# A change to a kernel

A Trainium2 kernel in raw Bass. Each change is traced through the code before it is run; then its result is given, and at the end why.

## The inputs

From the reference program:

~~~python
D_MODEL = 1024
BATCH = 1
SEQ = 512
DEPTH = 2
HEAD_DIM = 64
A_HEADS = 8
A_KV_HEADS = 2
B_HEADS = 8
B_KV_HEADS = 2
IDX_HEADS = 8
IDX_DIM = 64
WINDOW = 128
BLOCK = 128
TOPK_MAX = 256
ROPE_THETA = 10000.0
D_FF = ((-(-8 * D_MODEL // 3)) + 255) // 256 * 256
ALPHA = (2.0 * DEPTH) ** 0.25
BETA = (8.0 * DEPTH) ** -0.25
A_Q = A_HEADS * HEAD_DIM
A_KV = A_KV_HEADS * HEAD_DIM
B_Q = B_HEADS * HEAD_DIM
B_KV = B_KV_HEADS * HEAD_DIM
I_Q = IDX_HEADS * IDX_DIM
I_K = IDX_DIM
I_W = IDX_HEADS
_PIECES = [A_Q, A_KV, A_KV, B_Q, B_KV, B_KV, I_Q, I_K]
SPLITS = [int(v) for v in np.cumsum(_PIECES)]
D_IN = SPLITS[-1] + I_W
kernel_name = "hybrid_swa_sink_dsa_deepnorm_adaln"
_drawn_inputs = setup_inputs
def setup_inputs(seed: int = 0) -> dict:
    key = jax.random.key(seed)
    ks = jax.random.split(key, 20)
    f32 = jnp.float32
    nrm = lambda k, shape, s: jax.random.normal(k, shape, f32) * s
    x = nrm(ks[0], (BATCH, SEQ, D_MODEL), 1.0)
    c = nrm(ks[1], (BATCH, D_MODEL), 1.0)
    offset = jax.random.randint(ks[2], (BATCH, 1), 0, 1024, dtype=jnp.int32)
    positions = offset + jnp.arange(SEQ, dtype=jnp.int32)[None, :]
    w_ada = nrm(ks[3], (DEPTH, D_MODEL, 6 * D_MODEL), 0.5 * D_MODEL ** -0.5)
    b_ada = nrm(ks[4], (DEPTH, 6 * D_MODEL), 0.01)
    col_scale = np.ones((D_IN,), np.float32)
    col_scale[SPLITS[1]:SPLITS[2]] = BETA
    col_scale[SPLITS[4]:SPLITS[5]] = BETA
    w_in = nrm(ks[5], (DEPTH, D_MODEL, D_IN), D_MODEL ** -0.5) * jnp.asarray(col_scale)
    attn_sinks = nrm(ks[6], (DEPTH, A_HEADS), 1.0)
    g_a = 1.0 + nrm(ks[7], (DEPTH, A_Q), 0.02)
    g_b = 1.0 + nrm(ks[8], (DEPTH, B_Q), 0.02)
    w_o = nrm(ks[9], (DEPTH, A_Q + B_Q, D_MODEL), BETA * (A_Q + B_Q) ** -0.5)
    ln1_g = 1.0 + nrm(ks[10], (DEPTH, D_MODEL), 0.02)
    ln1_b = nrm(ks[11], (DEPTH, D_MODEL), 0.02)
    w_gate = nrm(ks[12], (DEPTH, D_MODEL, D_FF), D_MODEL ** -0.5)
    w_up = nrm(ks[13], (DEPTH, D_MODEL, D_FF), D_MODEL ** -0.5)
    w_down = nrm(ks[14], (DEPTH, D_FF, D_MODEL), BETA * D_FF ** -0.5)
    ln2_g = 1.0 + nrm(ks[15], (DEPTH, D_MODEL), 0.02)
    ln2_b = nrm(ks[16], (DEPTH, D_MODEL), 0.02)
    return {"x": x, "c": c, "positions": positions, "w_ada": w_ada, "b_ada": b_ada,
            "w_in": w_in, "attn_sinks": attn_sinks, "g_a": g_a, "g_b": g_b, "w_o": w_o,
            "ln1_g": ln1_g, "ln1_b": ln1_b, "w_gate": w_gate, "w_up": w_up, "w_down": w_down,
            "ln2_g": ln2_g, "ln2_b": ln2_b}
def setup_inputs(seed=0):
    import zlib
    import numpy as np
    out = dict(_drawn_inputs(seed))
    spreads = {}
    factors = {'attn_sinks': 4.013, 'g_a': 6.032, 'g_b': 5.72}
    for name, (base, spread) in spreads.items():
        noise = np.random.default_rng([zlib.crc32(name.encode()), seed]).standard_normal(out[name].shape)
        drawn = base * np.exp(spread * noise) if base else spread * noise
        out[name] = __import__('jax').numpy.asarray(drawn.astype(out[name].dtype))
    for name, factor in factors.items():
        out[name] = (out[name] * factor).astype(out[name].dtype)
    return out
~~~

## The kernel

This version passes the check below. Parts that the changes do not touch are left out, as marked.

~~~python
from contextlib import ExitStack
import numpy as np
import concourse.bass as bass
from concourse import mybir
F32 = mybir.dt.float32
F32R = mybir.dt.float32r
I32 = mybir.dt.int32
ALU = mybir.AluOpType
ACT = mybir.ActivationFunctionType
P = 128
D_MODEL, SEQ, DEPTH = 1024, 512, 2
HD = 64
HEADS = 8
KV_HEADS = 2
PAIRS = HEADS // KV_HEADS
TOPK = min(256, SEQ // 4)
D_FF = ((-(-8 * D_MODEL // 3)) + 255) // 256 * 256
ALPHA = (2.0 * DEPTH) ** 0.25
LN_EPS, RMS_EPS = 1e-5, 1e-6
ROPE_THETA = 10000.0
T = SEQ // P
KD = D_MODEL // P
HALF = D_MODEL // 2
FC = D_FF // P
FG = (12, FC - 12)
PW = 1024
CW = (512, 328, 512, 256, 512)
CK = (2, 2, 2, 4, 2)
CP = tuple(KD // k for k in CK)
C0P = tuple(sum(CP[:c]) for c in range(5))
WO_P = sum(CP)
GU_P = (WO_P + 8, WO_P + 8 + 2 * FG[0] + FG[0])
DN_P = (GU_P[0] + 2 * FG[0], GU_P[1] + 2 * FG[1])
NP = DN_P[1] + FG[1]
RING = 4
assert NP % RING == 0 and NP == 92 and D_MODEL == 1024 and SEQ == 512
PHASES = [(C0P[c], CP[c]) for c in range(5)] + [(WO_P, 4), (WO_P + 4, 4)]
for _g in range(2):
    PHASES += [(DN_P[_g], FG[_g] // 2), (DN_P[_g] + FG[_g] // 2, FG[_g] // 2)]
WO0, WO1, DN00, DN01, DN10, DN11 = range(5, 11)
BANKS = {0: 0, 1: 4, 2: 0, 3: 0, WO0: 0, WO1: 4, DN00: 0, DN01: 4, DN10: 4, DN11: 0}
GU_BANK = (4, 0)
UNITS = [("A", t) for t in range(T)] + [("B", 0), ("B", 1), ("B", 3), ("B", 2)]
IDX_TILES = (3, 2, 1)
WO0_ORDER = (0, 3, 1, 2)
SC_AT = (None, 0, 256, 640)
# ... lines 47 to 53 stand in the diff
LAG_NORM, LAG_ROOT, LAG_SCALE, LAG_Y, LAG_SPLIT = 6, 7, 8, 11, 12
QB_FRONT = 3
QB_STEPS = (None,) * QB_FRONT + (1,) + tuple(4 + 5 * n // 2 for n in range((T - 1) * CP[4]))
ROPE_AT = tuple(QB_STEPS[CP[4] * t + CP[4] - 1] + 2 for t in range(T))
QB_AT = (9, 21, 30, 45)
ASIDE_AT = (12, 18, 24, 30, 42, 46, 50, 54, 64, 65, 66, 67)
ASIDE_FROM = 3 * KD + 4
WO_AT = (42, 47, 52, 57)
GATE_AT = 63
GAIN_AT = (39, 44, 49, 54, 58, 60, 62, 64)
AFFINE_AT = (4, 8, 18, 28)
EARLY_ROUNDS = 2
INDEX_ROUNDS = 3
ROUNDS_AT = {1: [5 * n // 2 for n in range(TOPK // 8 - EARLY_ROUNDS)],
             2: [8, 12, 16, 19, 24, 26, 29] + [39, 41, 43, 46, 48, 50, 52],
             3: [1 + 13 * n // 4 for n in range(TOPK // 8 - EARLY_ROUNDS - INDEX_ROUNDS)]}
ROUND_TILES = {i: [t for t in IDX_TILES if i in ROUNDS_AT[t]] for i in range(64)}
MASKS_AT = {36: (1,), 41: (3,), 54: (2,)}
SH1, SC1, SH2, SC2, GT1, GT2 = range(6)
ADA_ORDER = ((0, SH1), (0, SC1), (0, SH2), (0, SC2), (0, GT1), (1, SH1), (1, SC1), (1, SH2), (1, SC2),
             (0, GT2), (1, GT1), (1, GT2))
ADA_COLUMNS = 8
SUM_FIRST = ((1, 3, 5, 7), (8, 9, 10))
VECTOR_FIRST = ((0, 2, 4, 6), (11, 12, 13, 14, 15))
MOD_WIDE = 64
TAKEN = -3.3e38
CUT = -3.1e38
NEG = -1.0e38
def keys_of(unit):
    kind, t = unit
    lo = max(t - 1, 0) * P if kind == "A" else 0
    return lo, (t + 1) * P
def build_trunk(nc, x, c_col, positions, inv_freq, weights, w_ada, b_ada, b_gate, ln_col, ln_row, sinks, g_col, out):
    with ExitStack() as ctx:
        def sb(name, shape, dt=F32, on=ctx):
            return on.enter_context(nc.sbuf_tensor(name, shape, dt))
        def sem(name):
            return ctx.enter_context(nc.semaphore(name))
        bank = [ctx.enter_context(nc.psum_tensor(f"bank{i}", [P, 512], F32)) for i in range(8)]
        w_raw = sb("w_raw", [P, RING, PW])
        w_hi = sb("w_hi", [P, RING, PW], F32R)
        w_lo = sb("w_lo", [P, RING, PW], F32R)
        xs = sb("xs", [P, T, D_MODEL])
        hT_hi = sb("hT_hi", [P, KD, SEQ], F32R)
        hT_lo = sb("hT_lo", [P, KD, SEQ], F32R)
        scratch = sb("scratch", [P, PW])
        ada_w = sb("ada_w", [P, RING, PW])
        ada_acc = sb("ada_acc", [P, 2, PW])
        gt_row = sb("gt_row", [P, D_MODEL])
        g_row = sb("g_row", [P, D_MODEL])
        b_row = sb("b_row", [P, D_MODEL])
# ... lines 105 to 107 left out
        cos_t = sb("cos_t", [P, T, HD])
        sin_t = sb("sin_t", [P, T, HD])
# ... lines 110 to 129 left out
        with ExitStack() as att:
            pq = sb("pq", [P, 2, T, 512], on=att)
            pk = sb("pk", [P, T, 256], on=att)
            v_b = sb("v_b", [P, T, P + HD], on=att)
            v_a = sb("v_a", [P, T, P + HD], on=att)
            wi = sb("wi", [P, T, HEADS], on=att)
            qT = sb("qT", [P, 2, PAIRS, SEQ], on=att)
            kiT = sb("kiT", [P, SEQ], on=att)
            kT = sb("kT", [P, 2, KV_HEADS, SEQ], on=att)
            scores = sb("scores", [P, SC_W], on=att)
            pT = sb("pT", [P, PT_RING, 512], on=att)
        prob = pq[:, 1]
        y = pk[:].rearrange("p t n -> p (t n)").rearrange("p (b n) -> p b n", b=2)
        angles = pq[:, 1, 0:2]
        queries = qT[:].rearrange("p a b s -> p (a b s)")
        keys = kT[:].rearrange("p a b s -> p (a b s)")
# ... lines 146 to 179 left out
        proj_evac = sem("proj_evac")
# ... lines 181 to 191 left out
        qk_ready = sem("qk_ready")
# ... lines 193 to 195 left out
        scored = sem("scored")
        masked = sem("masked")
# ... lines 198 to 227 left out
        rope_angle = sem("rope_angle")
        rope_table = sem("rope_table")
        def acc_of(g):
            return g % 2 if g < 5 else int(g not in (9, 11))
        def converted(l, p):
            return l * NP + p + 1
        def used(l, p):
            return RING + l * NP + p + 1
        def gained(p):
            l, j = p // NP, (p % NP - WO_P) % 4
            return [(slice(kk * 512, (kk + 1) * 512), gcol[:, l, j // 2, (2 * j + kk) % 4:(2 * j + kk) % 4 + 1])
                    for kk in range(2)]
        def slot(l, p):
            return (l * NP + p) % RING
        def place(q, t):
            return WO0_ORDER.index(t) if q == WO0 else t
        def wait_phase(eng, l, q, t):
            if place(q, t) < T - 1:
                eng.wait_ge(tile_done, l * 33 + 3 * q + place(q, t) + 1)
            else:
                eng.wait_ge(piece_used, used(l, PHASES[q][0] + PHASES[q][1] - 1))
        def dve_chunks(stage, t):
            return 0 if stage > 0 and t < 2 else 4
        def scaled_dve(stage, t):
            return t + 1 if stage == 0 else T + 2 * (stage - 1) + max(t - 1, 0)
        def h_part(stage, t):
            return gt_row if stage == 0 and t % 2 else scratch
        def parts_free(eng, stage, t):
            back = 2 if stage == 0 else 1
            if stage > 0 or t >= back:
                eng.wait_ge(h_hi, at_tile(stage, t) - back)
                eng.wait_ge(h_lo, at_tile(stage, t) - back)
        def at_tile(stage, t):
            return T * stage + t + 1
        def at_chunk(l, c, t):
            return 20 * l + 4 * c + t + 1
        def at_evac(l, c, t):
            return at_chunk(l, c, t) - T
        def at_roped(l, c, t):
            return (12 * l if c % 2 == 0 else 8 * l) + 4 * (c // 2) + t + 1
        def at_head(l, u, h):
            return 64 * l + 8 * u + h + 1
        def at_unit(l, u):
            return 8 * l + u + 1
        def at_z(l, q, t):
            return 24 * l + 4 * (q - WO0) + t + 1
        def rs_index(l, r):
            return 16 * l + r
        def qk_bank(c, t):
            return {0: 4 + t, 2: (4, 6, 7, 4)[t], 4: 2}[c]
        def index_bank(h):
            return bank[4 + (h + 2) % 4]
# ... lines 280 to 286 stand in the diff
        def wait_pT(eng, l, u, h):
            flat = [(a, b) for a in range(8) for b in range(HEADS) if (a, b) <= (u, h)]
            n_dve = sum(on_dve(a, b) for a, b in flat)
            if on_dve(u, h):
                eng.wait_ge(pT_dve, l * dve_heads + n_dve)
            else:
                eng.wait_ge(pT_act, l * (64 - dve_heads) + len(flat) - n_dve)
        def back(u, h, n):
            i = 8 * u + h - n
            return None if i < 0 else (i // 8, i % 8)
        def rope_views(c, t):
            heads = (8, 4, 8, 2, 8)[c]
            v = pk[:, t, 0:heads * HD] if c in (1, 3) else pq[:, (c // 2) % 2, t, :]
            parts = scratch if c % 2 == 0 else gt_row
            return heads, [a.rearrange("p (h d) -> p h d", h=heads)
                           for a in (v, parts[:, 0:heads * HD], parts[:, 512:512 + heads * HD])]
        def rotate(engine, c, t, src=None):
            heads, (v, a, b) = rope_views(c, t)
            if src is not None:
                v = src[:].rearrange("p (h d) -> p h d", h=heads)
            def over_heads(table):
                return table[:, t, :].unsqueeze(1).to_broadcast([P, heads, HD])
            halves = [x.rearrange("p h (two n) -> p h two n", two=2) for x in (v, b, over_heads(sin_t))]
            engine.tensor_tensor(halves[1], halves[0][:, :, ::-1, :], halves[2], ALU.mult)
            return engine.tensor_tensor(a, v, over_heads(cos_t), ALU.mult)
        def rotate_sum(engine, c, t):
            _, (v, a, b) = rope_views(c, t)
            return engine.tensor_tensor(v, a, b, ALU.add)
        block = ctx.enter_context(nc.Block())
        @block.sync
        def _(sp):
            for n in range(2 * KD):
                sp.dma_start(first_ada[n], w_ada[n // KD, n % KD]).then_inc(ada_first_in[n], 16)
            def load_x(t):
                sp.dma_start(xs[:, t, :], x[t]).then_inc(x_in[t], 16)
            def load_w(s):
                sp.dma_start(w_raw[:, s, :], weights[s]).then_inc(raw_in[s], 16)
            load_x(0)
            load_w(0)
            load_w(1)
            load_x(1)
            load_w(2)
            load_x(2)
            load_w(3)
            load_x(3)
            with sp.Fori(1, DEPTH * NP // RING) as i:
                for s in range(RING):
                    sp.wait_ge(lo_ready, i * RING + (s - RING + 1))
                    sp.dma_start(w_raw[:, s, :], weights[i * RING + s]).then_inc(raw_in[s], 16)
            for t in range(T):
                for half in range(2):
                    sp.wait_ge(out_ready, 2 * t + half + 1)
                    cols = slice(half * HALF, (half + 1) * HALF)
# ... lines 340 to 342 left out
        def _(pool):
# ... lines 344 to 357 left out
            def rope(l, c, t):
                pool.wait_ge(proj_evac, at_evac(l, c, t))
# ... lines 360 to 366 left out
            def rope_keys(l, t):
                pool.wait_ge(proj_evac, at_evac(l, 3, t))
# ... lines 369 to 384 left out
            def affine(stage, t):
                pool.wait_ge(row_in, 32 * stage)
                pool.wait_ge(x_transposed, at_tile(stage, t))
                for half in range(2):
                    cols = slice(half * HALF, (half + 1) * HALF)
# ... lines 390 to 392 left out
                for half in range(2):
                    cols = slice(half * HALF, (half + 1) * HALF)
# ... lines 395 to 422 left out
            for l in range(DEPTH):
# ... lines 424 to 432 left out
                for g in range(KV_HEADS):
                    other = slice((1 - g) * HD, (2 - g) * HD)
                    nc.gpsimd.memset(kT[other, :, g, :], 0.0).then_inc(keys_zeroed, 1)
# ... lines 436 to 476 left out
        def _(pe):
# ... lines 478 to 528 left out
            def accumulate(l, q, j0, j1, a_hi, a_lo, nk, width, wait_tile, wait_rows=None):
                p0, n = PHASES[q]
                for j in range(j0, j1):
# ... lines 532 to 535 left out
                    for t in range(T):
                        if j == 0:
                            wait_tile(t)
                        rows = slice(t * P, (t + 1) * P)
                        for kk in range(nk):
                            k = j * nk + kk
                            cols = slice(kk * width, (kk + 1) * width)
# ... lines 543 to 547 left out
                        elif j == n - 1:
                            m.then_inc(tile_done, 1)
            def finish_tile(l, q, t, a_hi, a_lo, wait_tile):
                p0, n = PHASES[q]
                rows = slice(t * P, (t + 1) * P)
                if n == 4:
                    wait_tile(t)
                for j in range(n - 4, n):
# ... lines 556 to 558 left out
                    for kk in range(2):
                        k = 2 * j + kk
                        cols = slice(kk * 512, (kk + 1) * 512)
# ... lines 562 to 567 left out
            def project_first(l):
                p0, n = PHASES[0]
                def block(t, j):
# ... lines 571 to 577 left out
                    rows = slice(t * P, (t + 1) * P)
                    for kk in range(CK[0]):
                        k = j * CK[0] + kk
                        cols = slice(kk * CW[0], (kk + 1) * CW[0])
# ... lines 582 to 585 left out
                    elif j == n - 1:
# ... lines 587 to 622 left out
            def project(l, c, j0, j1):
                def wait_tile(t):
# ... lines 625 to 627 left out
                    else:
                        if l == 0:
                            pe.wait_ge(rotated, at_roped(l, 0, t))
                        else:
                            pe.wait_ge(proj_evac, at_evac(l, 0, t))
                accumulate(l, c, j0, j1, hT_hi, hT_lo, CK[c], CW[c], wait_tile)
            def finish_queries(l, t):
                p0, n = PHASES[2]
                rows = slice(t * P, (t + 1) * P)
                for j in range(2, n):
# ... lines 638 to 640 left out
                    for kk in range(CK[2]):
                        k = j * CK[2] + kk
                        cols = slice(kk * CW[2], (kk + 1) * CW[2])
# ... lines 644 to 649 left out
            def project_keys(l, j, tiles):
                p = PHASES[3][0] + j
                s = slot(l, p)
                for t in tiles:
                    if t == 0:
                        wait_piece(l, p)
                    if j == 0:
                        pe.wait_ge(proj_evac, at_evac(l, 2, t))
                    rows = slice(t * P, (t + 1) * P)
                    for kk in range(CK[3]):
                        k = j * CK[3] + kk
                        cols = slice(kk * CW[3], (kk + 1) * CW[3])
                        m = split_product(bank[BANKS[3] + t][:, 0:CW[3]], hT_hi[:, k, rows], hT_lo[:, k, rows],
                                          w_hi[:, s, cols], w_lo[:, s, cols], k == 0, k == KD - 1)
                    if t == T - 1:
                        m.then_inc(piece_used, 1)
                    elif j == CP[3] - 1:
                        m.then_inc(tile_done, 1)
            def wait_bank2(l, before):
                kind, n = before
                if kind == "y":
                    pe.wait_ge(yT_hi, at_unit(l, n))
                    pe.wait_ge(yT_lo, at_unit(l, n))
                elif kind == "qb":
                    pe.wait_ge(qk_ready, at_chunk(l, 4, n))
                else:
                    pe.wait_ge(proj_evac, at_evac(l, 3, T - 1))
                    if l == 0:
                        pe.wait_ge(mod_taken, 3)
            def transpose_q(l, c, t, before=None):
                pe.wait_ge(roped, at_roped(l, c, t))
                if c == 0:
                    pe.wait_ge(proj_evac, at_evac(l, 1, t))
                elif c == 2:
                    pe.wait_ge(idx_acc, 24 * (l + 1))
                    if t == T - 1:
                        pe.wait_ge(qk_ready, at_chunk(l, 2, 0))
                else:
                    wait_bank2(l, before)
                for j in range(4):
                    m = pe.transpose(bank[qk_bank(c, t)][:, j * P:(j + 1) * P],
                                     pq[:, (c // 2) % 2, t, j * P:(j + 1) * P], ident[:])
                m.then_inc(qk_transposed, 1)
            def transpose_keys(l, c, t):
                pe.wait_ge(keys_roped, at_roped(l, c, t))
                if t == 0:
                    if c == 1:
                        pe.wait_ge(qk_ready, at_chunk(l, 0, 1))
                    else:
                        pe.wait_ge(proj_evac, at_evac(l, 3, 0))
                for j, b in enumerate((4, 5) if c == 1 else (0,)):
                    m = pe.transpose(bank[b][:, t * P:(t + 1) * P], pk[:, t, j * P:(j + 1) * P], ident[:])
                m.then_inc(qk_transposed, 1)
            def index_scores(l, i, h0, h1):
                t = IDX_TILES[i]
                for h in range(h0, h1):
                    n = 24 * l + 8 * i + h
                    if i == 0 and h < 3:
                        pe.wait_ge(qk_ready, at_chunk(l, 1, 0))
                    elif i == 0 and h == 3:
                        pe.wait_ge(qk_ready, at_chunk(l, 1, T - 1))
                    else:
                        pe.wait_ge(idx_acc, n - 3)
                    g = 64 * (h % 2)
                    pe.matmul(index_bank(h)[:, 0:(t + 1) * P], qT[g:g + HD, 0, h // 2, t * P:(t + 1) * P],
                              kiT[g:g + HD, 0:(t + 1) * P], start=True, stop=True).then_inc(idx_scored, 1)
            def head_scores(l, u, h):
                kind, t = UNITS[u]
                lo, hi = keys_of(UNITS[u])
                n = 8 * u + h
# ... lines 720 to 736 stand in the diff
                if before := back(u, h, 2):
                    wait_pT(pe, l, *before)
                n = 8 * u + h
                for b in range((hi - lo) // P):
                    m = pe.transpose(bank[6 + h % 2][:, b * P:(b + 1) * P],
                                     prob[:, n % P_RING, b * P:(b + 1) * P], ident[:])
                m.then_inc(p_transposed, 1)
            def head_values(l, u, h):
                kind, t = UNITS[u]
                lo, hi = keys_of(UNITS[u])
                wait_pT(pe, l, u, h)
                if h == 0:
                    if u >= 2:
                        pe.wait_ge(y_ready, at_unit(l, u - 2))
                    else:
                        pe.wait_ge(proj_evac, at_evac(l, 3, T - 1))
                v = v_a if kind == "A" else v_b
                g = 64 * (h % 2)
                nb = (hi - lo) // P
                w = P if h < HEADS - 1 else HD
                for b in range(nb):
                    m = pe.matmul(bank[u % 2][:, h * HD:h * HD + w], pT[:, h % PT_RING, b * P:(b + 1) * P],
                                  v[:, lo // P + b, g:g + w], start=b == 0, stop=b == nb - 1)
                m.then_inc(av_done, 1)
            def transpose_y(l, u, before):
                pe.wait_ge(y_ready, at_unit(l, u))
                wait_bank2(l, before)
                for j in range(4):
                    m = pe.transpose(bank[2][:, j * P:(j + 1) * P], y[:, u % 2, j * P:(j + 1) * P], ident[:])
                m.then_inc(y_transposed, 1)
            def project_qb(l, t, j):
                p = PHASES[4][0] + j
                if t == 0:
                    wait_piece(l, p)
                if j == 0 and t > 0:
                    pe.wait_ge(proj_evac, at_evac(l, 4, t - 1))
                rows = slice(t * P, (t + 1) * P)
                s = slot(l, p)
                for kk in range(CK[4]):
                    k = j * CK[4] + kk
                    cols = slice(kk * CW[4], (kk + 1) * CW[4])
                    m = split_product(bank[QB_BANK][:], hT_hi[:, k, rows], hT_lo[:, k, rows],
                                      w_hi[:, s, cols], w_lo[:, s, cols], k == 0, k == KD - 1)
                if t == T - 1:
                    m.then_inc(piece_used, 1)
                elif j == CP[4] - 1:
                    m.then_inc(tile_done, 1)
            def out_first(l, t):
                p0, n = PHASES[WO0]
                pe.wait_ge(yT_lo, at_unit(l, UNITS.index(("B", t))))
                if t < 2:
                    pe.wait_ge(y_squared, at_unit(l, 6 + t))
                elif t == 3:
                    pe.wait_ge(masked, at_head(l, 7, 7))
                rows = slice(t * P, (t + 1) * P)
                for j in range(n):
                    if t == WO0_ORDER[0]:
                        wait_piece(l, p0 + j)
                    s = slot(l, p0 + j)
                    for kk in range(2):
                        k = 2 * j + kk
                        cols = slice(kk * 512, (kk + 1) * 512)
                        m = split_product(bank[t][:], hT_hi[:, k, rows], hT_lo[:, k, rows],
                                          w_hi[:, s, cols], w_lo[:, s, cols], k == 0, k == KD - 1)
                    if t == WO0_ORDER[-1]:
                        m.then_inc(piece_used, 1)
                if t != WO0_ORDER[-1]:
                    m.then_inc(tile_done, 1)
# ... lines 805 to 811 stand in the diff
                    if i in QB_STEPS:
                        project_qb(l, QB_STEPS.index(i) // CP[4], QB_STEPS.index(i) % CP[4])
                    if 0 <= i - LAG_V < 64:
                        head_values(l, (i - LAG_V) // 8, (i - LAG_V) % 8)
                    if i == 64 + LAG_V:
                        pe.wait_ge(masked, at_head(l, 7, 7))
                        spread_gate(l, 0, 4)
                    if i - 64 - LAG_V in (0, 1):
                        out_first(l, WO0_ORDER[i - 64 - LAG_V])
                    if i in QB_AT:
                        transpose_q(l, 4, QB_AT.index(i), in_bank2)
                        in_bank2 = ("qb", QB_AT.index(i))
                    if (i - LAG_Y) % 8 == 7 and i > LAG_Y:
                        transpose_y(l, (i - LAG_Y) // 8, in_bank2)
                        in_bank2 = ("y", (i - LAG_Y) // 8)
            def gate_up(l, g):
                s0 = slot(l, GU_P[g])
                b0 = GU_BANK[g]
                def wait_turn(j, i):
                    pe.wait_ge(hi_ready, i * 4 + converted(l, GU_P[g] + j))
                    pe.wait_ge(lo_ready, i * 4 + converted(l, GU_P[g] + j))
                    pe.wait_ge(gate_read if j % 2 == 0 else gu_ready, i * 2 + (gu_before(l, g) + j // 2 + 1))
                def product(j, cols):
                    s = (s0 + j) % RING
                    for k in range(KD):
                        w = slice(k * P, (k + 1) * P)
                        m = split_product(bank[b0 + j][:, cols], w_hi[:, s, w], w_lo[:, s, w],
                                          hT_hi[:, k, cols], hT_lo[:, k, cols], k == 0, k == KD - 1)
                    return m
                def reduce_ada(i):
                    pe.wait_ge(ada_used, i * KD + 5 * KD)
                    for k in range(KD):
                        m = pe.matmul(bank[3][:, k:k + 1], ada_acc[:, 1, k * P:(k + 1) * P], ones[:, 0:1],
                                      start=True, stop=True)
                    m.then_inc(mod_reduced, 1)
                if g == 0:
                    for half in range(2):
                        pe.wait_ge(h_lo, at_tile(2 * l + 1, 2 * half + 1))
                        for j in range(4):
                            if half == 0:
                                wait_turn(j, 0)
                                pe.wait_ge(z_done, at_z(l, WO1, j))
                            m = product(j, slice(half * 256, (half + 1) * 256))
                            if half == 1:
                                m.then_inc(piece_used, 1)
                            elif j == 1:
                                transpose_x(2 * l + 1, T - 1, 0)
                else:
                    pe.wait_ge(z_done, at_z(l, DN00, T - 1))
                with_ada = (l, g) == (0, 0)
                for i0, i1 in ((1, 5), (5, 6)) if with_ada else ((1 - g, FG[g] // 2),):
                    with pe.Fori(i0, i1) as i:
                        for j in range(4):
                            wait_turn(j, i)
                            product(j, slice(0, SEQ)).then_inc(piece_used, 1)
                        if with_ada and i1 == 5:
                            reduce_ada(i)
            def down(l, g, half):
# ... lines 870 to 874 left out
                def wait_tile(t):
# ... lines 876 to 879 left out
                    elif q == DN00 and t == T - 1:
                        pe.wait_ge(mod_taken, ADA_COLUMNS)
                    elif q in (DN01, DN11) and t == 0:
# ... lines 883 to 885 left out
                    elif q == DN10:
# ... lines 887 to 911 left out
            for l in range(DEPTH):
# ... lines 913 to 932 left out
                if l == 0:
                    pe.wait_ge(proj_evac, at_evac(l, 3, 2))
# ... lines 935 to 939 left out
                def wait_wo1(t):
                    if t == 0:
                        pe.wait_ge(gt_taken, 2 * l + 1)
                        pe.wait_ge(masked, at_head(l, 7, 7))
# ... lines 944 to 948 left out
                pe.wait_ge(masked, at_head(l, 7, 7))
# ... lines 950 to 965 left out
        def _(act):
# ... lines 967 to 977 left out
            def build_h(stage, t, b0, upto):
# ... lines 979 to 984 left out
                elif t == 0 and stage > 0:
# ... lines 986 to 998 left out
            def evacuate(l, c, t):
                wait_phase(act, l, c, t)
                src = bank[QB_BANK if c == 4 else BANKS[c] + t]
                if c in (0, 2, 4):
                    if l > 0 and c == 0:
                        act.wait_ge(qk_transposed, at_chunk(l - 1, 4, t))
                    elif l > 0 and c == 2:
                        act.wait_ge(p_transposed, 64 * l)
                    nc.scalar.activation(pq[:, (c // 2) % 2, t, :], src[:], ACT.Copy).then_inc(proj_evac, 1)
                elif c == 1:
                    if l > 0:
                        act.wait_ge(qk_transposed, at_chunk(l - 1, 3, t))
                    for d in range(2):
                        nc.scalar.activation(pk[:, t, d * HD:(d + 1) * HD], src[:, 0:HD], ACT.Copy)
                    nc.scalar.activation(pk[:, t, P:2 * P], src[:, HD:HD + P], ACT.Copy)
                    nc.scalar.activation(v_b[:, t, 0:P], src[:, HD + P:HD + 2 * P], ACT.Copy)
                    nc.scalar.activation(v_b[:, t, P:P + HD], src[:, HD + P:2 * HD + P], ACT.Copy)
                    nc.scalar.activation(wi[:, t, :], src[:, HD + 2 * P:HD + 2 * P + HEADS], ACT.Copy,
                                         scale=HEADS ** -0.5 * HD ** -0.5).then_inc(proj_evac, 1)
                else:
                    act.wait_ge(qk_transposed, at_chunk(l, 1, t))
                    nc.scalar.activation(pk[:, t, 0:P], src[:, 0:P], ACT.Copy)
                    nc.scalar.activation(v_a[:, t, 0:P], src[:, P:2 * P], ACT.Copy)
                    nc.scalar.activation(v_a[:, t, P:P + HD], src[:, P:P + HD], ACT.Copy).then_inc(proj_evac, 1)
            def copy_q(l, c, t):
                act.wait_ge(qk_transposed, at_chunk(l, c, t))
                if c == 4 and t == 0:
                    act.wait_ge(idx_scored, 24 * (l + 1))
                nc.scalar.activation(qT[:, (c // 2) % 2, :, t * P:(t + 1) * P],
                                     bank[qk_bank(c, t)][:].rearrange("p (j s) -> p j s", j=4), ACT.Copy)\
                    .then_inc(qk_ready, 1)
            def copy_keys(l, c):
                act.wait_ge(qk_transposed, at_chunk(l, c, T - 1))
                if c == 1:
                    nc.scalar.activation(kiT[:], bank[4][:], ACT.Copy).then_inc(qk_ready, 1)
                for g in range(KV_HEADS):
                    half = slice(g * HD, (g + 1) * HD)
                    nc.scalar.activation(kT[half, c // 2, g, :], bank[5 if c == 1 else 0][half, :], ACT.Copy)\
                        .then_inc(qk_ready, 1 if (c, g) == (1, 0) else 2)
# ... lines 1038 to 1041 left out
            def exponential(l, u, h):
                lo, hi = keys_of(UNITS[u])
                n = 8 * u + h
                act.wait_ge(masked, at_head(l, u, h))
                p = prob[:, n % P_RING, 0:hi - lo]
                nc.scalar.activation(p, p, ACT.Exp, scale=-1.0, bias=nmax[:, u % 2, h:h + 1],
                                     accum_out=rowsum[:, u % 2, h:h + 1]).then_inc(probs, 1)
            def copy_p(l, u, h):
                lo, hi = keys_of(UNITS[u])
                act.wait_ge(p_transposed, at_head(l, u, h))
                if before := back(u, h, PT_RING):
                    act.wait_ge(av_done, at_head(l, *before))
                nc.scalar.activation(pT[:, h % PT_RING, 0:hi - lo], bank[6 + h % 2][:, 0:hi - lo], ACT.Copy)\
# ... lines 1055 to 1068 left out
            def split_y(l, u):
                kind, t = UNITS[u]
# ... lines 1071 to 1074 left out
            def attention(l):
                for i in range(64 + LAG_SPLIT):
# ... lines 1077 to 1080 left out
                    if i < 64:
                        exponential(l, i // 8, i % 8)
                        u, h = i // 8, i % 8
                        if h == 7 and UNITS[u][0] == "A":
# ... lines 1085 to 1131 left out
            for l in range(DEPTH):
# ... lines 1133 to 1145 left out
                for n in range(6):
# ... lines 1147 to 1150 left out
                    elif n <= T:
# ... lines 1152 to 1182 left out
        def _(dve):
# ... lines 1184 to 1206 left out
            def first_vector(g):
                for i, n in enumerate(VECTOR_FIRST[g]):
# ... lines 1209 to 1212 left out
                    for half in range(2):
                        cols = slice(half * HALF, (half + 1) * HALF)
# ... lines 1215 to 1226 left out
            def ada_piece(n, k, g):
                dve.wait_ge(ada_in[n % RING], 16 * ((n - 2 * KD) // RING + 1))
                acc = ada_acc[:, acc_of(g), :]
                if k == 0:
                    if g == 11:
                        dve.wait_ge(gt_spread, 2)
                    elif g >= 2:
# ... lines 1234 to 1256 left out
            def take_gate(l, which, b):
                dve.wait_ge(gate_in[which], 16 * (l + 1))
                dve.wait_ge(gt_spread, 2 * l + which + 1)
                for half in range(2):
                    cols = slice(half * HALF, (half + 1) * HALF)
# ... lines 1262 to 1274 left out
            def split_h(stage, t):
                dve.wait_ge(h_hi, at_tile(stage, t))
                cols = slice(t * P, (t + 1) * P)
                nc.vector.tensor_tensor(hT_lo[:, :, cols], h_part(stage, t)[:].rearrange("p (k s) -> p k s", k=KD),
                                        hT_hi[:, :, cols].bitcast(F32), ALU.subtract).then_inc(h_lo, 1)
            def rope(l, c, t):
                dve.wait_ge(proj_evac, at_evac(l, c, t))
# ... lines 1282 to 1286 left out
                wait_phase(dve, 0, 0, t)
                if t == 0:
                    dve.wait_ge(h_hi, at_tile(0, T - 1))
                    dve.wait_ge(h_lo, at_tile(0, T - 1))
                else:
                    dve.wait_ge(roped, at_roped(0, 0, t) - 1)
                rotate(nc.vector, 0, t, bank[BANKS[0] + t]).then_inc(rotated, 1)
                dve.wait_ge(rotated, at_roped(0, 0, t))
                rotate_sum(nc.vector, 0, t).then_inc(roped, 1)
            def add_index_head(l, i, h):
                t = IDX_TILES[i]
                w = (t + 1) * P
                n = 24 * l + 8 * i + h
                dve.wait_ge(relu_done, n + 1)
                part = index_bank(h)[:, 0:w]
                sc = scores[:, SC_AT[t]:SC_AT[t] + w]
                weight = wi[:, t, h:h + 1]
                if h == 0:
                    nc.vector.tensor_scalar(sc, part, weight, None, ALU.mult).then_inc(idx_acc, 1)
                else:
                    nc.vector.scalar_tensor_tensor(out=sc, in0=part, scalar=weight, in1=sc, op0=ALU.mult, op1=ALU.add)\
                        .then_inc(idx_acc, 1)
                dve.wait_ge(idx_acc, n + 1)
                if h == HEADS - 1:
                    own = scores[:, SC_AT[t] + t * P:SC_AT[t] + w]
                    step(nc.vector.tensor_tensor(own, own, band[:, P:2 * P], ALU.add))
                    top_step[t] = steps[0]
            def top_max(t):
                sc = scores[:, SC_AT[t]:SC_AT[t] + (t + 1) * P]
                dve.wait_ge(dve_step, top_step[t])
                nc.vector.max(top8[:, t, :], sc).then_inc(dve_step, 1)
                steps[0] += 1
                top_step[t] = steps[0]
            def top_replace(t):
                sc = scores[:, SC_AT[t]:SC_AT[t] + (t + 1) * P]
                dve.wait_ge(dve_step, top_step[t])
                nc.vector.match_replace(out=sc, in_to_replace=top8[:, t, :], in_values=sc, imm_value=TAKEN)\
                    .then_inc(dve_step, 1)
                steps[0] += 1
                top_step[t] = steps[0]
            def top_rounds(r0, r1):
                for r in range(r0, r1):
                    for t in IDX_TILES:
                        top_max(t)
                    for t in IDX_TILES:
                        top_replace(t)
            def top_mask(t):
                sc = scores[:, SC_AT[t]:SC_AT[t] + (t + 1) * P]
                dve.wait_ge(dve_step, top_step[t])
                step(nc.vector.tensor_scalar(sc, sc, CUT, NEG, ALU.is_gt, ALU.mult))
            def mask_scores(l, u, h):
# ... lines 1338 to 1344 stand in the diff
                    dve.wait_ge(qk_transposed, at_chunk(l, 2, T - 1))
                if h == 0 and u >= 2:
                    dve.wait_ge(probs, at_head(l, u - 2, 7))
                if kind == "A":
                    mask = band[:] if t > 0 else band[:, P:2 * P]
                    start = nsink[:, l, h:h + 1]
# ... lines 1351 to 1357 stand in the diff
                lo, hi = keys_of(UNITS[u])
                dve.wait_ge(p_transposed, at_head(l, u, h))
                if before := back(u, h, PT_RING):
                    dve.wait_ge(av_done, at_head(l, *before))
                nc.vector.tensor_copy(pT[:, h % PT_RING, 0:hi - lo], bank[6 + h % 2][:, 0:hi - lo]).then_inc(pT_dve, 1)
            def sink_difference(l, u):
                dve.wait_ge(masked, at_head(l, u, 7))
                nc.vector.tensor_tensor(es[:, u % 2, :], nmax[:, u % 2, :], nsink[:, l, :], ALU.subtract)\
                    .then_inc(sink_diff, 1)
            def norm_y(l, u):
                kind, t = UNITS[u]
                b = u % 2
                dve.wait_ge(probs, at_head(l, u, 7))
                total = rowsum[:, b, :]
                if kind == "A":
                    dve.wait_ge(sink_exp, 4 * l + u + 1)
                    step(nc.vector.tensor_tensor(es[:, b, :], rowsum[:, b, :], es[:, b, :], ALU.add))
                    total = es[:, b, :]
                step(nc.vector.reciprocal(recip[:, b, :], total))
                dve.wait_ge(av_done, at_head(l, u, 7))
                if u >= 2:
                    dve.wait_ge(y_transposed, at_unit(l, u - 2))
                nc.vector.tensor_tensor(y[:, b, :].rearrange("p (h d) -> p h d", h=HEADS),
                                        bank[b][:].rearrange("p (h d) -> p h d", h=HEADS),
                                        recip[:, b, :].unsqueeze(2).to_broadcast([P, HEADS, HD]), ALU.mult)\
                    .then_inc(y_normed, 1)
            def ask_root(l, u):
                n = rs_index(l, u)
                dve.wait_ge(y_squared, at_unit(l, u))
                nc.vector.tensor_scalar(rs_in[:, n:n + 1], mean_sq[:, u % 2, :], RMS_EPS, None, ALU.add)\
                    .then_inc(rs_asked, 1)
            def split_y(l, u):
                kind, t = UNITS[u]
                k0 = 0 if kind == "A" else 4
                dve.wait_ge(yT_hi, at_unit(l, u))
                cols = slice(t * P, (t + 1) * P)
                nc.vector.tensor_tensor(hT_lo[:, k0:k0 + 4, cols], bank[2][:].rearrange("p (k s) -> p k s", k=4),
                                        hT_hi[:, k0:k0 + 4, cols].bitcast(F32), ALU.subtract).then_inc(yT_lo, 1)
            def residual(l, q, t, first):
                half = (q - WO0) % 2
                cols = slice(half * HALF, (half + 1) * HALF)
                wait_phase(dve, l, q, t)
                if q == WO0 and l > 0:
                    dve.wait_ge(affine_done, at_tile(2 * l - 1, t))
                nc.vector.tensor_tensor(ztmp[:], bank[BANKS[q] + t][:], gt_row[:, cols], ALU.mult)\
                    .then_inc(z_done, 1)
                dve.wait_ge(z_done, at_z(l, q, place(q, t)))
                step(nc.vector.scalar_tensor_tensor(out=xs[:, t, cols], in0=xs[:, t, cols],
                                                    scalar=ALPHA if first else 1.0, in1=ztmp[:],
                                                    op0=ALU.mult, op1=ALU.add))
                if q in (WO0, WO1, DN10, DN11):
# ... lines 1409 to 1421 left out
            def output_tile(t):
                r = rs_index(DEPTH - 1, 12 + t)
                dve.wait_ge(row_in, 32 * 2 * DEPTH)
                for half in range(2):
                    cols = slice(half * HALF, (half + 1) * HALF)
# ... lines 1427 to 1431 left out
                for half in range(2):
                    cols = slice(half * HALF, (half + 1) * HALF)
# ... lines 1434 to 1504 left out
            def attention(l):
                for i in range(64 + LAG_SPLIT):
                    for t in ROUND_TILES.get(i, ()):
                        top_max(t)
                    if i < 64:
                        u, h = i // 8, i % 8
                        mask_scores(l, u, h)
                        if h == 7 and UNITS[u][0] == "A":
# ... lines 1513 to 1531 left out
            def feed(l, g):
# ... lines 1533 to 1553 left out
                for i0, i1 in ((0, 1), (1, 5), (5, 6)) if with_ada else ((0, FG[g] // 2),):
                    with dve.Fori(i0, i1) as i:
                        for f in range(2):
# ... lines 1557 to 1565 left out
                            at = bass.ds(i * 2 + f, 1)
                            nc.vector.tensor_tensor(gu_lo[:, at, :], gu[:, f:f + 1, :],
                                                    gu_hi[:, at, :].bitcast(F32), ALU.subtract)\
# ... lines 1569 to 1677 left out
def weight_pieces(w_in, w_o, w_gate, w_up, w_down):
# ... lines 1679 to 1689 left out
    for half in range(2):
        cols = slice(half * HALF, (half + 1) * HALF)
# ... lines 1692 to 1694 left out
    for g in range(2):
        for f in range(FG[g]):
            cols = slice((f0 + f) * P, (f0 + f + 1) * P)
# ... lines 1698 to 1711 left out
def kernel(x, c, positions, w_ada, b_ada, w_in, attn_sinks, g_a, g_b, w_o,
# ... lines 1713 to 1721 left out
    one, zero = np.ones((D_MODEL,), np.float32), np.zeros((D_MODEL,), np.float32)
# ... lines 1723 to 1726 left out
    before = np.concatenate([np.stack([one, zero])[None], rows[:-1]])
    arrays = {
# ... lines 1729 to 1731 left out
        "inv_freq": (ROPE_THETA ** (-np.arange(HD // 2) / (HD // 2))).astype(np.float32)[None],
# ... lines 1733 to 1751 left out
~~~

## The check

Each version is built for the chip and then run in the instruction-level simulator with its race detector on. The run must end, and the outputs must be finite and agree with the reference within bounds. A version can fail by a data race, a semaphore race, a deadlock, NaN or inf, wrong values, a read of memory that it has not written, or a refusal by the build. The simulator fills memory that was never written with NaN and refuses most reads of bytes that still belong to an earlier tile.

## Change 1, to the kernel above

~~~diff
--- before.py
+++ after.py
@@ -47,7 +47,7 @@
 SC_W = 1152
 P_RING = 4
 QB_BANK = 5
-QB_FREE = 40
+PAIRED = 48
 PT_RING = 4
 DVE_HEADS = (3, 7)
 LAG_T, LAG_V = 3, 5
@@ -280,7 +280,9 @@
         def gu_before(l, g):
             return l * FC + g * FG[0]
         def s_bank(n):
-            return bank[3 + n % 2] if n < QB_FREE else bank[(QB_BANK, 3, 4)[(n - QB_FREE) % 3]]
+            return bank[3 + n // 2 % 2] if n < PAIRED else bank[(QB_BANK, 3, 4)[(n - PAIRED) % 3]]
+        def at_scores(l, n):
+            return (64 - PAIRED // 2) * l + (n // 2 + 1 if n < PAIRED else n + 1 - PAIRED // 2)
         def on_dve(u, h):
             return u >= 6 and h in DVE_HEADS
         dve_heads = 2 * len(DVE_HEADS)
@@ -720,17 +722,21 @@
                 if n < 2:
                     pe.wait_ge(qk_ready, at_chunk(l, 3, T - 1))
                     pe.wait_ge(proj_evac, at_evac(l, 3, T - 1))
-                else:
-                    pe.wait_ge(masked, at_head(l, u, h) - (2 if n < QB_FREE else 3))
-                if n == QB_FREE:
+                elif n >= 4:
+                    pe.wait_ge(masked, at_head(l, u, h) - 3)
+                if n == PAIRED:
                     pe.wait_ge(proj_evac, at_evac(l, 4, T - 1))
                 if kind == "B" and h == 0:
                     pe.wait_ge(qk_ready, at_chunk(l, 4, t))
                 if n == 0:
                     pe.wait_ge(keys_zeroed, 2 * (l + 1))
                 a = int(kind == "A")
-                pe.matmul(s_bank(n)[:, 0:hi - lo], qT[:, a, h // 2, t * P:(t + 1) * P],
-                          kT[:, a, h % 2, lo:hi], start=True, stop=True).then_inc(scored, 1)
+                if n < PAIRED:
+                    pe.matmul(s_bank(n)[:, 0:2 * (hi - lo)], qT[:, a, h // 2, t * P:(t + 1) * P],
+                              kT[:, a, :, lo:hi], start=True, stop=True).then_inc(scored, 1)
+                else:
+                    pe.matmul(s_bank(n)[:, 0:hi - lo], qT[:, a, h // 2, t * P:(t + 1) * P],
+                              kT[:, a, h % 2, lo:hi], start=True, stop=True).then_inc(scored, 1)
             def transpose_p(l, u, h):
                 lo, hi = keys_of(UNITS[u])
                 pe.wait_ge(probs, at_head(l, u, h))
@@ -805,7 +811,7 @@
             def attention(l):
                 in_bank2 = ("chunk", 3)
                 for i in range(64 + LAG_Y):
-                    if i < 64:
+                    if i < PAIRED and i % 2 == 0 or PAIRED <= i < 64:
                         head_scores(l, i // 8, i % 8)
                     if 0 <= i - LAG_T < 64:
                         transpose_p(l, (i - LAG_T) // 8, (i - LAG_T) % 8)
@@ -1338,7 +1344,7 @@
                 kind, t = UNITS[u]
                 lo, hi = keys_of(UNITS[u])
                 n = 8 * u + h
-                dve.wait_ge(scored, at_head(l, u, h))
+                dve.wait_ge(scored, at_scores(l, n))
                 if n >= P_RING:
                     dve.wait_ge(p_transposed, at_head(l, u, h) - P_RING)
                 else:
@@ -1351,7 +1357,8 @@
                 else:
                     mask = scores[:, SC_AT[t]:SC_AT[t] + hi - lo] if t > 0 else band[:, P:2 * P]
                     start = 3.0e38
-                nc.vector.tensor_tensor_reduce(out=prob[:, n % P_RING, 0:hi - lo], in0=s_bank(n)[:, 0:hi - lo],
+                at = (hi - lo) * (n % 2) if n < PAIRED else 0
+                nc.vector.tensor_tensor_reduce(out=prob[:, n % P_RING, 0:hi - lo], in0=s_bank(n)[:, at:at + hi - lo],
                                                in1=mask, scale=-(HD ** -0.5), scalar=start, op0=ALU.add,
                                                op1=ALU.min, accum_out=nmax[:, u % 2, h:h + 1]).then_inc(masked, 1)
             def copy_p(l, u, h):
~~~

### Trace

1. The diff, hunk by hunk.
 - Constants: `QB_FREE = 40` goes and `PAIRED = 48` comes.
 - `s_bank`: below 48 the bank is `3 + n // 2 % 2`; from 48 on it is the cycle (5, 3, 4). New `at_scores(l, n)` gives the count of `scored`.
 - `head_scores`: the `masked` wait becomes `elif n >= 4` with minus 3, and the chunk 4 evacuation wait moves to n = 48. Below 48 one matmul writes `2 * (hi - lo)` columns from `kT[:, a, :, lo:hi]`.
 - PE `attention`: below 48 only even i calls `head_scores`.
 - `mask_scores`: it waits on `at_scores`, and reads at column `at`.

2. Widths. `UNITS` is A0, A1, A2, A3, B0, B1, B3, B2, so n < 48 covers u = 0 to 5. `keys_of` gives 128 for A0, 256 for A1 to A3, 128 for B0 and 256 for B1. Pairs are therefore 256 or 512 fp32 columns, at most 2 KiB, one bank. B3 (512 keys) and B2 (384) are the units that could not be paired, and they start exactly at n = 48. The Trainium skill's PSUM page limits a matmul output to one bank of 512 fp32, and 512 meets it.

3. Is the pair's arithmetic that of two single heads? For n = 2j the old calls used `qT[:, a, h // 2, ...]` with `kT[:, a, 0, lo:hi]`, then the same `qT` slice with `kT[:, a, 1, lo:hi]`. Heads h and h+1 share h // 2, as units have eight heads and pairs never straddle one. The moving operand streams g = 0 keys and then g = 1 keys, so columns 0:W hold the even head and W:2W the odd one. The reader uses `at = (hi - lo) * (n % 2)`: n = 0 in A0 reads 0:128, n = 1 reads 128:256, and n = 11 in A1 reads 256:512. These agree.

4. Operand legality. The stationary operand is [128, 128] fp32 and the moving one [128, 2, W] fp32, with dim 0 stepping partitions and later dims staying inside the row of `kT` ([P, 2, 2, 512]). The output is [128, 2W] flat. Does a rank difference matter? The element counts are equal, 2W on both sides, and the hardware takes element steps. The Trainium skill does not say that ranks must match; a builder check of shapes is the remaining unknown. The DVE still has just one tensor input from PSUM, the other being `band` or `scores`.

5. Are both halves of `kT` ready at n = 0, which now reads g = 1 as well? `keys_zeroed` is awaited at 2 * (l + 1), both memsets. `at_chunk(l, 3, 3)` = 20l + 16. `copy_keys(l, 1)` adds 1 + 1 + 2 = 4 and `copy_keys(l, 3)` adds 2 + 2, so 16 is reached only after both g copies of chunk 3. Both were waited for on PE before the matmul.

6. First use of banks 3 and 4. n = 0 writes bank 3 after `proj_evac` of (3, T-1) and qk_ready 16. n = 2 writes bank 4 with no wait of its own, since 2 is neither < 2 nor >= 4. Is bank 4 free? Its latest earlier readers are the index accumulations, and copies for chunk 2 tiles 0 and 3, which end at qk_ready 12. PE passed 16 at n = 0 before reaching n = 2, and `transpose_q(l, 2, ...)` had waited `idx_acc` 24(l+1). The bank is free.

7. Reuse while paired. n = 4 writes bank 3, last read by heads 0 and 1. The wait is masked >= 5 - 3 = 2: both heads. n = 6, bank 4: masked >= 4, heads 2 and 3 done. n = 24, bank 3 (24 // 2 = 12): masked >= 22, so heads to 21, including 20 and 21. n = 46, bank 4: masked >= 44, heads 42 and 43 done. A DVE read of one bank overlaps only a PE write of the other, so no collision arises.

8. The seam.
 - n = 48, bank 5: `project_qb` last wrote it at step 31 (the last entry, 4 + 55 // 2 = 31), and PE waits `at_evac(l, 4, T - 1)`.
 - n = 49, bank 3: last held 44 and 45; masked >= 47 covers head 46, hence both.
 - n = 50, bank 4: held 46 and 47; masked >= 48 covers both.
 - n = 51, bank 5: masked >= 49 covers head 48.
 - n = 63: 15 % 3 = 0, bank 5; masked >= 61 covers head 60, its previous user.
 No stale overwrite is found.

9. `scored` counts. Per layer: 24 pairs plus 16 singles = 40, and the base is (64 - 24) * l = 40l. n = 0 and 1 want 1; n = 47 wants 24; n = 48 wants 25; n = 63 wants 40; layer 1 n = 0 wants 41. One queue increments, its matmuls complete in order, so the threshold names one matmul. Every printed waiter on `scored` is `mask_scores`. Left-out lines cannot be examined for another.

10. Do removed odd-step waits open anything? Odd i no longer stalls on `masked`. `transpose_p` has its own `probs` and `wait_pT`, `head_values` its `wait_pT` and `y_ready`, `transpose_q` its `roped`. Moving the evacuation wait from 40 to 48 matters to bank 5 only, and `transpose_q` for chunk 4 still waits `roped`, which follows the evacuation. After attention, `out_first` for t = 3 and `spread_gate` wait `masked` at (7, 7), the last score read.

11. Can it lock? PE at step n needs mask n-3, which needs `p_transposed` of head n-7, issued at step n-4. At n = 48 masked 46 means head 45, needing transpose 41 at step 44. Mask n+1 gets its scores earlier than before. B starts at 32, 40, 48 and 56 are even or single steps, so the `qk_ready` waits for h == 0 are still issued; the transposes at 9, 21, 45 and 30 precede them. No cycle appears.

12. Each pair is one matmul with `start=True, stop=True`, so no second group clears bits while another is open in that bank. Unwritten columns are never read: the read ends at 2W.

13. Weighing: no fault was found. The riskiest access is the write of a pair over its bank's previous pair, closed by `pe.wait_ge(masked, at_head(l, u, h) - 3)`, with the seam at n = 49 and 50 closed by the same line. Residual doubt lies in the rank of the matmul's operands and unseen waits on `scored`. The forecast is a pass.

Verdict before the run: it passes the check (chance of passing: 86 in 100).

### Result

The version passed the check. It also gave the right result on a Trainium2 chip.

## Why change 1 passed

A near version failed with a data race:

~~~text
PsumBankConflict: PSUM bank conflict (core 0): PE WRITE(bank3) and the earlier PE WRITE(bank3) both use PSUM bank 3, partitions 0-31, and nothing orders them: the earlier instruction is PE instruction #557 and engine PE is only synchronized with PE instructions through #550. PSUM collision: two Tensor Engine matmuls from different row tiles (stationary operands at SBUF partitions 0 and 64, tiling mode 64x128) write the same PSUM bank quadrant (partitions 0-127 and 0-127) without ordering. The PE array runs different row tiles of one tiling mode concurrently; on trn2 this is NRT error 1004 (PSUM_COLLISION) at 4 or more fp32 columns per matmul and silently wrong sums at 1-2 columns.
[cut]
~~~

From that version to this one (the hunks that bear on the fault; 2 others are left out):

~~~diff
--- before.py
+++ after.py
@@ -282,7 +281,7 @@
             return l * FC + g * FG[0]
         def s_bank(n):
-            if n < WINDOW_HEADS:
-                return bank[3 + n // 2 % 2][:, n % 2 * 2 * P:(n % 2 + 1) * 2 * P]
-            return bank[3 + n % 2] if n < QB_FREE else bank[(QB_BANK, 3, 4)[(n - QB_FREE) % 3]]
+            return bank[3 + n // 2 % 2] if n < PAIRED else bank[(QB_BANK, 3, 4)[(n - PAIRED) % 3]]
+        def at_scores(l, n):
+            return (64 - PAIRED // 2) * l + (n // 2 + 1 if n < PAIRED else n + 1 - PAIRED // 2)
         def on_dve(u, h):
             return u >= 6 and h in DVE_HEADS
@@ -717,17 +716,4 @@
                     pe.matmul(index_bank(h)[:, 0:(t + 1) * P], qT[g:g + HD, 0, h // 2, t * P:(t + 1) * P],
                               kiT[g:g + HD, 0:(t + 1) * P], start=True, stop=True).then_inc(idx_scored, 1)
-            def window_scores(l, u, h):
-                t = UNITS[u][1]
-                lo, hi = keys_of(UNITS[u])
-                n = 8 * u + h
-                if n < 4:
-                    pe.wait_ge(qk_ready, at_chunk(l, 3, T - 1))
-                    pe.wait_ge(proj_evac, at_evac(l, 3, T - 1))
-                else:
-                    pe.wait_ge(masked, at_head(l, u, h) - 3)
-                for i in range(2):
-                    half = slice(i * HD, (i + 1) * HD)
-                    pe.matmul(s_bank(n + i)[:, 0:hi - lo], qT[half, 1, h // 2, t * P:(t + 1) * P],
-                              kT[half, 1, i, lo:hi], start=True, stop=True).then_inc(scored, 1)
             def head_scores(l, u, h):
                 kind, t = UNITS[u]
@@ -737,7 +723,7 @@
                     pe.wait_ge(qk_ready, at_chunk(l, 3, T - 1))
                     pe.wait_ge(proj_evac, at_evac(l, 3, T - 1))
-                else:
-                    pe.wait_ge(masked, at_head(l, u, h) - (2 if n < QB_FREE else 3))
-                if n == QB_FREE:
+                elif n >= 4:
+                    pe.wait_ge(masked, at_head(l, u, h) - 3)
+                if n == PAIRED:
                     pe.wait_ge(proj_evac, at_evac(l, 4, T - 1))
                 if kind == "B" and h == 0:
@@ -746,6 +732,10 @@
                     pe.wait_ge(keys_zeroed, 2 * (l + 1))
                 a = int(kind == "A")
-                pe.matmul(s_bank(n)[:, 0:hi - lo], qT[:, a, h // 2, t * P:(t + 1) * P],
-                          kT[:, a, h % 2, lo:hi], start=True, stop=True).then_inc(scored, 1)
+                if n < PAIRED:
+                    pe.matmul(s_bank(n)[:, 0:2 * (hi - lo)], qT[:, a, h // 2, t * P:(t + 1) * P],
+                              kT[:, a, :, lo:hi], start=True, stop=True).then_inc(scored, 1)
+                else:
+                    pe.matmul(s_bank(n)[:, 0:hi - lo], qT[:, a, h // 2, t * P:(t + 1) * P],
+                              kT[:, a, h % 2, lo:hi], start=True, stop=True).then_inc(scored, 1)
             def transpose_p(l, u, h):
                 lo, hi = keys_of(UNITS[u])
@@ -822,8 +812,6 @@
                 in_bank2 = ("chunk", 3)
                 for i in range(64 + LAG_Y):
-                    if WINDOW_HEADS <= i < 64:
+                    if i < PAIRED and i % 2 == 0 or PAIRED <= i < 64:
                         head_scores(l, i // 8, i % 8)
-                    elif i < WINDOW_HEADS and i % 2 == 0:
-                        window_scores(l, i // 8, i % 8)
                     if 0 <= i - LAG_T < 64:
                         transpose_p(l, (i - LAG_T) // 8, (i - LAG_T) % 8)
@@ -1370,5 +1358,6 @@
                     mask = scores[:, SC_AT[t]:SC_AT[t] + hi - lo] if t > 0 else band[:, P:2 * P]
                     start = 3.0e38
-                nc.vector.tensor_tensor_reduce(out=prob[:, n % P_RING, 0:hi - lo], in0=s_bank(n)[:, 0:hi - lo],
+                at = (hi - lo) * (n % 2) if n < PAIRED else 0
+                nc.vector.tensor_tensor_reduce(out=prob[:, n % P_RING, 0:hi - lo], in0=s_bank(n)[:, at:at + hi - lo],
                                                in1=mask, scale=-(HD ** -0.5), scalar=start, op0=ALU.add,
                                                op1=ALU.min, accum_out=nmax[:, u % 2, h:h + 1]).then_inc(masked, 1)
~~~

The easiest place to break is a pair of heads whose scores share one bank. In the near version, `window_scores` issued two matmuls from `qT[half, 1, ...]` and `kT[half, 1, i, lo:hi]`, with `half` at partitions 0 and 64, into the two column halves of one bank. The message names this: bank 3, stationary operands at partitions 0 and 64, tiling mode 64x128, nothing ordering them. The particular heads are not named; a pair of one `window_scores` call is likely. By the message and the Trainium skill's PSUM page, different row tiles of one tiling mode may not write one PSUM bank quadrant at once, disjoint columns included.

This version issues one matmul, `s_bank(n)[:, 0:2 * (hi - lo)]` from `kT[:, a, :, lo:hi]`, over all 128 partitions, so there is no second row tile. The heads stay separate because `nc.gpsimd.memset(kT[other, :, g, :], 0.0)` zeroes the other half of each key group, awaited by `pe.wait_ge(keys_zeroed, 2 * (l + 1))`. The widest pair is 512 fp32 columns, exactly one bank. Reuse against the DVE reader is held by `pe.wait_ge(masked, at_head(l, u, h) - 3)`: n = 4 waits for 2, so heads 0 and 1 have been read.

The trace in hindsight. The forecast was right. Steps 3, 4 and 12 decided it: one 128-partition matmul per pair, with matching columns; step 7 closed bank reuse. The trace did not name the row-tile conflict that the near version met, nor say that zeroed key halves keep the two heads apart, though step 5 checked both memsets.

Step 10: "Odd i no longer stalls on `masked`" is false from 49 on; `PAIRED <= i < 64` still calls `head_scores` there, so n = 49 waits for 47. The remaining numbers recount, among them 40 increments of `scored` per layer, 25 at n = 48 and 40 at n = 63.

The result settles the rank doubt of step 4 and the doubt of step 9 about unseen waits on `scored`. Step 10's claim that `roped` follows the evacuation rests partly on left-out lines.

To carry over. When the scores of two heads are packed into one PSUM bank, check whether separate matmuls take stationary operands from different row groups, such as partitions 0 and 64. If one full-height matmul replaces them, check the zeroed operand halves, the one-bank width, the semaphore counts and the wait covering both heads before reuse.
